# A change to a kernel

A Trainium2 kernel in raw Bass. Each change is traced through the code before it is run; then its result is given, and at the end why.

## The inputs

From the reference program:

~~~python
D_MODEL = 1024
BATCH = 1
SEQ = 512
DEPTH = 1
CHUNK = 64
Q_BLOCK = 128
MEM_TOKENS = 256
D_MIX = D_MODEL
RWKV_HEAD = 64
RWKV_WIDTH = D_MIX // 2
RWKV_HEADS = RWKV_WIDTH // RWKV_HEAD
DECAY_LORA = 64
AAA_LORA = 64
GATE_LORA = 128
RWKV_COLS = 3 * RWKV_WIDTH + DECAY_LORA + AAA_LORA + GATE_LORA
GN_EPS = 64e-5
DIFF_WIDTH = D_MIX - RWKV_WIDTH
DIFF_HEADS = 4
DIFF_VDIM = DIFF_WIDTH // DIFF_HEADS
DIFF_QKDIM = DIFF_VDIM // 2
DIFF_COLS = 3 * DIFF_WIDTH
D_IN_TOTAL = RWKV_COLS + DIFF_COLS
MEM_HEADS = 4
MEM_HEAD_DIM = D_MODEL // MEM_HEADS
D_FF = 4 * D_MODEL
RMS_EPS = 1e-5
NEG_INF = -1e30
DEPTH_2 = 2
HEAD_DIM = 128
EPS = 1e-6
N_HEADS_A = 4
A_WIDTH = N_HEADS_A * HEAD_DIM
IDX_HEADS = 8
IDX_DIM = 64
IDX_TOPK_MAX = 256
N_HEADS_B = 4
GLA_DK = 64
GLA_DV = 128
GLA_GATE_RANK = 16
GLA_TAU = 16.0
B_WIDTH = N_HEADS_B * GLA_DV
N_HEADS_C = 8
C_WIDTH = N_HEADS_C * HEAD_DIM
SB_QBLOCK = 128
ROPE_THETA = 500000.0
ROPE_FRACTION = 4
D_FF_2 = 4 * D_MODEL
def setup_inputs(seed=0):
    out = dict(first_inputs(seed))
    for name, value in second_inputs(seed + 1).items():
        if name != "x":
            out[name + "_2"] = value
    return out
def setup_inputs(seed=0):
    import zlib
    import numpy as np
    out = dict(_drawn_inputs(seed))
    spreads = {}
    factors = {'a0': 2.705,
     'k_k': 2.719,
     'lnx_b': 4.222,
     'norm_mem_w': 6.081,
     'norm_src_w': 4.614,
     'gq_a_2': 8.0,
     'gk_a_2': 8.0,
     'g_gla_2': 6.909,
     'gq_c_2': 8.0,
     'gk_c_2': 8.0}
    for name, (base, spread) in spreads.items():
        noise = np.random.default_rng([zlib.crc32(name.encode()), seed]).standard_normal(out[name].shape)
        drawn = base * np.exp(spread * noise) if base else spread * noise
        out[name] = __import__('jax').numpy.asarray(drawn.astype(out[name].dtype))
    for name, factor in factors.items():
        out[name] = (out[name] * factor).astype(out[name].dtype)
    return out
~~~

## The kernel

This version passes the check below. Parts that the changes do not touch are left out, as marked.

~~~python
from contextlib import ExitStack
import math
import numpy as np
import concourse.bass as bass
from concourse import mybir
F32 = mybir.dt.float32
F32R = mybir.dt.float32r
ACT = mybir.ActivationFunctionType
ALU = mybir.AluOpType
AX = mybir.AxisListType
LN_EXP = "natural_log_exp_and_others"
P = 128
S = 512
# ... lines 14 to 68 left out
def constants():
# ... lines 70 to 79 left out
    def rope(name, head, width):
        rot = width // 4
        half = rot // 2
        inv = np.power(500000.0, -np.arange(half, dtype=np.float32) * 2.0 / rot).astype(np.float32)
        ang = t.astype(np.float32)[None, :] * inv[:, None]
        cos, sin, m = np.ones((P, S)), np.zeros((P, S)), np.zeros((P, P))
        for base in range(0, P, width):
            for j in range(half):
                cos[base + j] = cos[base + half + j] = np.cos(ang[j])
                sin[base + j] = sin[base + half + j] = np.sin(ang[j])
                m[base + half + j, base + j] = -1.0
                m[base + j, base + half + j] = 1.0
# ... lines 92 to 121 left out
        self.sems, self.own, self.n, self.latest = sems, own, {}, None
    def inc(self, name=None):
        name = name or self.own
        self.n[name] = self.n.get(name, 0) + 1
        self.latest = (self.sems[name], self.n[name])
        return self.sems[name], 1
def build(nc, x_d, mem_d, w_d, c_d, v_d, out_d):
    ctx = ExitStack()
    with ctx:
# ... lines 131 to 144 left out
        AR, AR_PARTS = sb_both("AR", [P, NA, S])
# ... lines 146 to 148 left out
        PB = [ctx.enter_context(nc.psum_tensor(f"PB{i}", [P, S], F32)) for i in range(8)]
        names = ["w_used", "w_round", "w_split", "x_hi", "x_lo", "vt_ev", "vt_tr", "hid_sq", "hid_hi", "half_h", "act_step",
# ... lines 151 to 159 left out
                 "idx_acc", "a_sq", "a_mm", "a_rs", "a_sc", "lv_d", "lv_e", "lv_in", "lvl_mm", "lvl_ev", "g_eb", "g_ed",
                 "gla_out", "g_ede", "ke_in", "ke_tr", "ke_ev", "kv2_mm", "sh_ev", "go_mm", "go_sq", "go_nm", "go_ln", "go_rs",
                 "go_ev", "c_sq", "c_nm", "c_rs", "c_sc", "c_rln", "c_abs", "c_exp", "c_l", "c_nl", "c_la", "c_prob"]
        sems = {n: ctx.enter_context(nc.semaphore(n)) for n in names}
# ... lines 164 to 189 left out
        MAPS = {"diff": 2, "mem": 1, "A": 1, "C": 0}
        BASE, EXPB, s0, e0 = {}, {}, 0, 0
        for a in STEPS:
            BASE[a], EXPB[a] = s0, e0
            s0 += len(STEPS[a])
            e0 += len(STEPS[a]) * MAPS[a]
        PIPE = 3
        N_MIX, N_SRC, N_MEM, N_MLP, N_FINAL, N_FFN0, N_MIX1, N_FFN1 = range(8)
        RES = {N_MEM: 0, N_MLP: 8, N_FINAL: 16, N_FFN0: 24, N_MIX1: 32, N_FFN1: 40, None: 48}
        RSN = (N_MLP, N_FFN0, N_FFN1)
        RS_DONE = {N_MIX: 1, N_SRC: 2, N_MEM: 3, N_MLP: 4, N_FFN0: 5, N_MIX1: 6, N_FFN1: 7}
        SQ_USE = {N_MLP: 0, N_FFN0: 1, N_MIX1: 2, N_FFN1: 3}
        LAMP, LAME, NLAM, SUBW, KA1 = SM[:, 0:2], SM[:, 2:4], SM[:, 4:5], SM[:, 5:6], SM[:, 6:10]
        ECH = SM[:, 16:48].rearrange("p (a c) -> p a c", c=8)
        def nmax(i, m=0, n=1):
            return SM[:, 48 + 2 * (i % 4) + m:48 + 2 * (i % 4) + m + n]
        def psum_of(i, m=0, n=1):
            return SM[:, 56 + 2 * (i % 4) + m:56 + 2 * (i % 4) + m + n]
        def recip(i, m=0, n=1):
            return SM[:, 64 + 2 * (i % 4) + m:64 + 2 * (i % 4) + m + n]
        def tile(t):
            return slice(t * P, (t + 1) * P)
        def pk(a, n=1, w=None):
            return AR[:, a:a + n, :].rearrange("p a (h n) -> p (a h) n", n=w)
        AQ_, BQ_, TU_, X_, L_ = ((41, 43), (45, 47), (49, 21), 51, (52, 53))
        TOKA, TOKB, TOKK, TOKV = ([pk(a, 1, 128) for a in ab] for ab in ((54, 63), (55, 56), (57, 58), (59, 60)))
        BP, KP = pk(61, 1, 128), pk(62, 1, 128)
        TA, W1, SA, P1 = pk(39, 1, 64), pk(40, 1, 128), pk(18, 1, 128), pk(20, 1, 128)
        GS = [pk(a, 1, 128) for a in (15, 16, 17)]
        TG = pk(19, 1, 128)
        def sub(plane, half, n):
            return AR[64 * half:64 * half + 64, plane, 64 * n:64 * n + 64]
        mview = AR[:, 0:8, :].rearrange("p a (b m) -> p (a b) m", m=MEM)
        MT, MN = mview[:, 0:8, :], mview[:, 8:16, :]
        MK = AR[:, 8:12, :].rearrange("p a (b m) -> p (a b) m", m=MEM)
        MV = AR[:, 19:23, :].rearrange("p (t a) n -> p t (a n)", t=2)
        MNH = arr(40, 44).rearrange("p a (b m) -> p (a b) m", m=MEM)
        MNL = arr(4, 8).rearrange("p a (b m) -> p (a b) m", m=MEM)
        MQ, MO = AR[:, 48:56, :], AR[:, 40:48, :]
        MPR, MPT = AR[:, 32:34, :], AR[:, 34:36, :]
        SPLITS = {"mix": [53, 54, 55, 56, 57, 59, 60, 58], "src": None, "out": range(24, 32), "mem": range(24, 32),
                  "mo": range(0, 8), "mlp0": range(48, 56), "ab": [34, 56, 57, 58, 59, 60, 61, 62],
                  "oab": range(18, 26), "mlp1": range(40, 48), "c": range(48, 56), "oc": range(8, 16),
                  "mlp2": range(40, 48)}
        ORDER = {"oab": (4, 5, 6, 7, 0, 1, 2, 3)}
        def k_order(x):
            return ORDER.get(x, range(KT))
        SPLIT_NO = {name: n for n, name in enumerate(SPLITS)}
        def x_full(x, k):
            return MN[:, k, :] if x == "src" else MO[:, k, :] if x == "mo" else CQ[:, k, :] if x == "oc" else HN[:, k, :]
        def x_hi(x, k):
            return MNH[:, k, :] if x == "src" else arr(SPLITS[x][k], SPLITS[x][k] + 1)[:, 0, :]
        def x_lo(x, k):
            plane = 40 + k if x == "mo" else k if x == "oc" else 48 + k if x == "mlp1" else None
            return MNL[:, k, :] if x == "src" else HNR[:, k, :] if plane is None else arr(plane, plane + 1)[:, 0, :]
        IQ, IK, MISC = AR[:, 0:4, :], AR[:, 4, :], AR[:, 47, :]
        QA, KA, VA = AR[:, 6:10, :], AR[:, 10:14, :], AR[:, 14:18, :]
        GQ, GK, GV, OG = AR[:, 18:20, :], AR[:, 20:22, :], AR[:, 22:26, :], AR[:, 26:30, :]
        SCORE, RLU, T1 = AR[:, 30:34, :], AR[:, 35:37, :], AR[:, 37, :]
        WORK, EQ = AR[:, 35, :], AR[:, 36, :]
        ACC1, ACC2, FSQ1, FSQ2 = AR[:, 35, :], AR[:, 36, :], AR[:, 37:39, :], AR[:, 39:41, :]
        FLN, RS1, FMS, RSAB = AR[:, 41, :], AR[:, 42, :], AR[:, 43, :], AR[:, 63, :]
        COSI, SINI = AR[:, 5, :], AR[:, 30, :]
        SQA, RA, GB = AR[:, 38:40, :], AR[:, 40:42, :], AR[:, 42:44, :]
        GE = [AR[:, 44:46, :], AR[:, 46:48, :]]
        GQE, GKE, ATT = AR[:, 48:50, :], AR[:, 50:52, :], AR[:, 52:56, :]
        GEB, GED = AR[:, 0:2, :], AR[:, 2:4, :]
        GKT = AR[:, 38:40, :].rearrange("p a (t n) -> p (a t) n", n=256)
        GSH = AR[:, 40:42, :].rearrange("p a (t n) -> p (a t) n", n=256)
        GSQ = AR[:, 44:48, :]
        APR, APT = AR[:, 35:37, :], AR[:, 38:40, :]
        IW = SM[:, 80:112].rearrange("p (t h) -> p t h", h=8)
        TOP = SM[:, 112:120]
        NGT = SM[:, 120:121]
        GQS, GCS = SM[:, 121:122], SM[:, 122:123]
        RSTOK, GFM = SM[:, 124:128], SM[:, 128:136]
        VT = {"diff": 0, "mem": 4, "ab": 12, "c": 20}
        EV2 = 50
        EV3 = EV2 + 13
        QK_AT, V_AT = range(10, 26, 2), range(11, 26, 2)
        EVD = {i: n + 1 for n, i in enumerate([*range(5, 10), *QK_AT, *range(26, 30)])}
        LEVELS = [None, 1, 2, 4, 8, 16, 32, 64]
        LEVEL_AT = {11 + 2 * l: l for l in range(8)}
        INDEX_STEPS = [(t, h) for t in range(1, TT) for h in range(8)]
        def v_plane(n):
            return VA[:, n, :] if n < 4 else GV[:, n - 4, :]
        def rope_plane(j):
            return IQ[:, j, :] if j < 4 else IK if j == 4 else QA[:, j - 5, :] if j < 9 else KA[:, j - 9, :]
        CQ, CK, CV = AR[:, 0:8, :], AR[:, 8:16, :], AR[:, 16:24, :]
        CL, CN, CPR = (AR[:, a:a + 4, :] for a in (24, 28, 32))
        CR, CSQ, CRS = (AR[:, a:a + 2, :] for a in (36, 38, 40))
        CPT = AR[:, 42:46, :]
        C_ROUNDS = range(-4, 19)
        def PT_of(name):
            return {"diff": PT, "mem": MPT, "A": APT}[name]
        block = ctx.enter_context(nc.Block())
        @block.sync
        def _(sp):
            sp.dma_start(C[:, 0:FIRST_CONSTS], c_d[:, 0:FIRST_CONSTS]).then_inc(sems["c_in"], 16)
            for k in range(0, KT, 2):
                sp.dma_start(H[:, k:k + 2, :], x_d[:, k:k + 2, :]).then_inc(x_in[k // 2], 16)
            for j in range(RING):
                sp.dma_start(W[:, j, :], w_d[j, :, :]).then_inc(slot_loaded[j], 16)
            sp.dma_start(C[:, FIRST_CONSTS:], c_d[:, FIRST_CONSTS:]).then_inc(sems["c_rest"], 16)
            for u in range(RING, STREAM_UNITS):
                sp.wait_ge(sems["w_split"], u - RING + 1)
                sp.dma_start(W[:, u % RING, :], w_d[FETCH[u], :, :]).then_inc(slot_loaded[u % RING], 16)
            for k in range(KT):
                sp.wait_ge(sems["norm_h"], RES[None] + k + 1)
                sp.dma_start(out_d[:, k, :], H[:, k, :]).then_inc(sems["stored"], 16)
            sp.wait_ge(sems["stored"], 16 * KT)
        @block.gpsimd
        def _(pool):
            pool.wait_ge(sems["c_in"], 16)
            for u in range(STREAM_UNITS):
                pool.wait_ge(slot_loaded[u % RING], 16 * (u // RING + 1))
                if u >= 2:
                    pool.wait_ge(sems["w_used"], u - 1)
                w = W[:, u % RING, :]
                pool.tensor_scalar(WH[:, u % 2, :], w, 1.0, 1.0, ALU.mult, ALU.mult).then_inc(sems["w_round"], 1)
                pool.wait_ge(sems["w_round"], u + 1)
                pool.tensor_tensor(WL[:, u % 2, :], w, WH[:, u % 2, :].bitcast(F32), ALU.subtract)\
                    .then_inc(sems["w_split"], 1)
        @block.scalar
        def _(act):
            A = Count(sems, "act_step")
            ends = [0]
            def end_stage():
                ends[0] += 1
                act.drain().then_inc(sems["stage"], 1)
                act.wait_ge(sems["stage"], 3 * ends[0])
            def f(out, in_, func, **k):
                return act.activation(out, in_, func, **k)
            def rstd(n, eps, w=S):
                act.wait_ge(sems["norm_ms"], n + 1)
                f(LN[:, 0:w], PB[4][:, 0:w], ACT.Ln, scale=1.0 / 1024, bias=sc(eps)).then_inc(*A.inc())
                act.wait_ge(*A.latest)
                f(RS[:, 0:w], LN[:, 0:w], ACT.Exp, scale=-0.5).then_inc(*A.inc("norm_rs"))
            def split_residual(n, x, w, sq, acc):
                for k in range(KT):
                    act.wait_ge(sems["norm_h"], RES[n] + k + 1)
                    f(x_hi(x, k), H[:, k, :], ACT.Copy, scale=w(k)).then_inc(*A.inc("x_hi"))
                    if k >= 3:
                        act.wait_ge(sems["sq_used"], 6 * SQ_USE[n] + k - 2)
                    f(sq[:, k % 2, :] if k else acc, H[:, k, :], ACT.Square).then_inc(*A.inc("norm_sq"))
            def round_plane(x, k):
                f(x_hi(x, k), x_full(x, k), ACT.Copy).then_inc(*A.inc("x_hi"))
            def round_x(x, norm=None):
                for k in range(KT):
                    if norm is not None:
                        act.wait_ge(sems["norm_out"], norm * KT + k + 1)
                    f(x_hi(x, k), x_full(x, k), ACT.Copy).then_inc(*A.inc("x_hi"))
            def used(name, i):
                act.wait_ge(sems["w_used"], UNIT[name] + i + 1)
            act.preload_act_table_set("natural_log")
            act.dma_start(V[:, :], v_d).then_inc(sems["v_in"], 16)
            act.wait_ge(sems["c_in"], 16)
            act.wait_ge(sems["v_in"], 16)
            for k in range(KT):
                if k % 2 == 0:
                    act.wait_ge(x_in[k // 2], 16)
                f(SQ[:, k, :], H[:, k, :], ACT.Square).then_inc(*A.inc("norm_sq"))
            rstd(N_MIX, "eps1")
            act.wait_ge(sems["lam_mm"], 1)
            f(LAME, PB[7][:, 0:2], ACT.Exp).then_inc(*A.inc("lam_exp"))
            round_x("mix", N_MIX)
            for m in range(14):
                used("rwkv_lora", m)
                f(PX[:, m, 1:PW], PB[m % 4][:, :], ACT.Copy).then_inc(*A.inc("ev_act"))
                if m == 5:
                    act.wait_ge(sems["lora_in"], 2)
                    f(PX[0:64, LORA, 1:PW], PX[0:64, LORA, 1:PW], ACT.Tanh).then_inc(*A.inc())
                    f(PX[:, GD, 1:PW], PX[:, GD, 1:PW], ACT.Sigmoid).then_inc(*A.inc("sig_ready"))
            for p in range(4):
                act.wait_ge(sems["prep_mm"], p + 1)
                f(SIG[:, p, :], PB[4 + p][:, :], ACT.Sigmoid, bias=vec("w0", p, p + 1)).then_inc(*A.inc("prep_act"))
            for p in range(4):
                act.wait_ge(sems["prep_mm"], 4 + p + 1)
                f(AG[:, p, :], PB[4 + p][:, :], ACT.Sigmoid, bias=vec("a0", p, p + 1)).then_inc(*A.inc("prep_act"))
            for p in range(4):
                act.wait_ge(sems["prep_mm"], 8 + p + 1)
                f(GT[:, p, :], PB[4 + p][:, :], ACT.Copy).then_inc(*A.inc("prep_act"))
            for m in range(4):
                used("diff_q", m)
                f(DQ[:, m, :], PB[(14 + m) % 4][:, :], ACT.Copy, scale=0.125).then_inc(*A.inc("ev_act"))
            for p in range(4):
                act.wait_ge(sems["kkln_in"], p + 1)
                f(CS[:, p, :], CS[:, p, :], ACT.Ln).then_inc(*A.inc())
            act.wait_ge(*A.latest)
            for p in range(4):
                f(CS[:, p, :], CS[:, p, :], ACT.Exp, scale=-0.5, bias=sc("kkb")).then_inc(*A.inc("kk_rs"))
            for m in range(4):
                used("diff_k", m)
                f(DK[:, m, :], PB[(18 + m) % 4][:, :], ACT.Copy).then_inc(*A.inc("ev_act"))
            for p in range(4):
                act.wait_ge(sems["cs_ready"], p + 1)
                f(SIG[:, p, :], SIG[:, p, :], ACT.Exp, scale=-DEC).then_inc(*A.inc("exp_ready"))
                if p >= 2:
                    act.wait_ge(sems["exp_used"], p - 1)
                f(TMP[:, p % 2, :], CS[:, p, :], ACT.Exp, scale=DEC).then_inc(*A.inc("exp_ready"))
                f(CS[:, p, :], CS[:, p, :], ACT.Exp, scale=-DEC).then_inc(*A.inc("exp_ready"))
            for m in range(5):
                if m < 4:
                    used("diff_v", m)
                    f(DV[:, m, :], PB[(22 + m) % 4][:, :], ACT.Copy).then_inc(*A.inc("vt_ev"))
                if m:
                    act.wait_ge(sems["vt_tr"], VT["diff"] + m)
                    f(DV[:, m - 1, :], PB[4 + (m - 1) % 2][:, :], ACT.Copy).then_inc(*A.inc("ev_act"))
            def tr_evac(name, j, n, bank=0):
                b = BASE[name]
                act.wait_ge(sems["tr_mm"], b + j + 1)
                if j >= 2:
                    act.wait_ge(sems["pv_mm"], b + j - 1)
                f(PT_of(name)[:, j % 2, 0:n * P], PB[bank][:, 0:n * P], ACT.Copy).then_inc(*A.inc("tr_ev"))
            steps = STEPS["diff"]
            for i in range(len(steps) + PIPE + 2):
                if i < len(steps):
                    w = (steps[i][1] + 1) * P
                    act.wait_ge(sems["sc_max"], i + 1)
                    if i >= 2:
                        act.wait_ge(sems["tr_mm"], i - 1)
                    f(PR1[:, i % 2, 0:w], PB[4 + 2 * (i % 2)][:, 0:w], ACT.Exp, bias=nmax(i, 0), accum_out=psum_of(i, 0))\
                        .then_inc(*A.inc("sc_exp"))
                    f(PR2[:, i % 2, 0:w], PB[5 + 2 * (i % 2)][:, 0:w], ACT.Exp, bias=nmax(i, 1), accum_out=psum_of(i, 1))\
                        .then_inc(*A.inc("sc_exp"))
                if 2 <= i < len(steps) + 2:
                    tr_evac("diff", i - 2, steps[i - 2][1] + 1)
                j = i - PIPE
                if 0 <= j < len(steps) and steps[j][1] == TT - 1:
                    h = steps[j][0]
                    act.wait_ge(sems["pv_mm"], j + 1)
                    if h:
                        act.wait_ge(sems["on_mm"], h)
                    f(OSQ, PB[2 + h % 2][:, :], ACT.Square).then_inc(*A.inc("on_sq"))
                j = i - PIPE - 1
                if 0 <= j < len(steps) and steps[j][1] == TT - 1:
                    h = steps[j][0]
                    act.wait_ge(sems["on_mm"], h + 1)
                    if h:
                        act.wait_ge(sems["on_out"], h)
                    f(OLN, PB[1][:, :], ACT.Ln, scale=1.0 / P, bias=sc("eps1")).then_inc(*A.inc())
                    act.wait_ge(*A.latest)
                    f(OLN, OLN, ACT.Exp, scale=-0.5).then_inc(*A.inc("on_rs"))
            end_stage()
            def tokens_ev(t, n, bank):
                act.wait_ge(sems["ch_tr"], 4 * t + n + 1)
                f((TOKA, TOKV, TOKB, TOKK)[n][t % 2], PB[bank][:, :].rearrange("p (a n) -> p a n", n=P), ACT.Copy)\
                    .then_inc(*A.inc("ch_trev"))
            def level_ev(t, l):
                act.wait_ge(sems["lv_tu"], 5 * t + l + 1)
                if l < 4:
                    f(AR[:, TU_[t % 2], :], PB[1][:, :], ACT.Copy).then_inc(*A.inc("lv_tev"))
                f(AR[:, TU_[t % 2] + 1, :], PB[2][:, :], ACT.Copy).then_inc(*A.inc("lv_uev"))
            def y_evict(t):
                act.wait_ge(sems["y_mm"], t + 1)
                for c in range(2):
                    o = t * P + 64 * c
                    f(HN[:, 0:4, o:o + 64], PB[5 + c][:, 0:256].rearrange("p (a n) -> p a n", n=64), ACT.Copy).then_inc(*A.inc("y_ev"))
            for n in range(4):
                tokens_ev(0, n, (7, 3, 7, 5)[n])
            for t in range(TT):
                level_ev(t, 0)
                level_ev(t, 1)
                if t < 3:
                    tokens_ev(t + 1, 0, 7)
                level_ev(t, 2)
                if t:
                    y_evict(t - 1)
                level_ev(t, 3)
                if t < 3:
                    for n in range(1, 4):
                        tokens_ev(t + 1, n, (7, 3, 7, 5)[n])
                act.wait_ge(sems["p1_mm"], t + 1)
                f(P1, PB[6][:, :].rearrange("p (a n) -> p a n", n=P), ACT.Copy).then_inc(*A.inc("p1_ev"))
                level_ev(t, 4)
                act.wait_ge(sems["ta_mm"], t + 1)
                for c in range(2):
                    f(TA[:, 4 * c:4 * c + 4, :], PB[4 + c][:, 0:256].rearrange("p (a n) -> p a n", n=64), ACT.Copy)\
                        .then_inc(*A.inc("ta_ev"))
                act.wait_ge(sems["w1_mm"], t + 1)
                f(W1, PB[2][:, :].rearrange("p (a n) -> p a n", n=P), ACT.Copy, scale=-1.0).then_inc(*A.inc("w1_ev"))
            y_evict(TT - 1)
            act.dma_start(MT, mem_d).then_inc(sems["mem_in"], 16)
            act.preload_act_table_set("natural_log")
            for p in range(4):
                act.wait_ge(sems["gn_c"], p + 1)
                f(SIG[:, p, :], HN[:, p, :], ACT.Square).then_inc(*A.inc("gn_sq"))
            for p in range(4):
                act.wait_ge(sems["gn_mm"], 4 + p + 1)
                f(SIG[:, p, :], PB[4 + p][:, :], ACT.Ln, scale=1.0 / 64, bias=sc("gn")).then_inc(*A.inc("gn_ln"))
            act.wait_ge(*A.latest)
            for p in range(4):
                f(SIG[:, p, :], SIG[:, p, :], ACT.Exp, scale=-0.5).then_inc(*A.inc("gn_rs"))
            act.preload_act_table_set("natural_log")
            act.wait_ge(sems["mem_in"], 16)
            for k in range(KT):
                f(SQ[:, k, 0:MEM], MT[:, k, :], ACT.Square).then_inc(*A.inc("norm_sq"))
            rstd(N_SRC, "eps1", MEM)
            round_x("src", N_SRC)
# ... lines 489 to 493 left out
            act.preload_act_table_set("natural_log")
# ... lines 495 to 536 left out
            def mlp(n):
                for half in range(2):
                    done = 32 * n + 16 * half
# ... lines 540 to 553 left out
            act.preload_act_table_set(LN_EXP)
# ... lines 555 to 566 left out
            def scaled_tokens(dst, bank):
                for t in range(TT):
                    ins = f(dst[:, tile(t)], PB[bank][:, tile(t)], ACT.Copy, scale=RSTOK[:, t:t + 1])
# ... lines 570 to 577 left out
            for i in range(30):
# ... lines 579 to 584 left out
                if i < 5 or i in V_AT:
                    dst = IQ[:, i, :] if i < 4 else IK if i == 4 else v_plane(V_AT.index(i))
                    act.wait_ge(sems["w_used"], UNIT["i_q"] + i + 1)
                    f(dst, PB[i % 2][:, :], ACT.Copy).then_inc(*A.inc("ev_act" if i < 5 else "vt_ev"))
# ... lines 589 to 591 left out
                if i == 7:
                    for p in range(2):
                        act.wait_ge(sems["gate_in"], p + 1)
                        f(GE[1][:, p, :], GE[0][:, p, :], ACT.Abs).then_inc(*A.inc())
                    act.wait_ge(*A.latest)
                    f(GE[1], GE[1], ACT.Exp, scale=-1.0).then_inc(*A.inc())
                    act.wait_ge(*A.latest)
                    f(GE[1], GE[1], ACT.Ln, bias=sc("one")).then_inc(*A.inc("gate_ln"))
# ... lines 600 to 615 left out
                if i in LEVEL_AT and LEVEL_AT[i] < 7:
                    l = LEVEL_AT[i] + 1
                    act.wait_ge(sems["lv_d"], l)
                    f(GE[l % 2], GE[l % 2], ACT.Abs).then_inc(*A.inc())
                    act.wait_ge(*A.latest)
                    f(GE[l % 2], GE[l % 2], ACT.Exp, scale=-1.0 / 16).then_inc(*A.inc("lv_e"))
# ... lines 622 to 634 left out
            act.preload_act_table_set(LN_EXP)
# ... lines 636 to 668 left out
            act.preload_act_table_set(LN_EXP)
# ... lines 670 to 682 left out
            for r in C_ROUNDS:
# ... lines 684 to 714 left out
                if r % 2 == 0 and hd < 8:
                    for c, x in enumerate((CQ, CK)):
# ... lines 717 to 740 left out
        def _(dve):
# ... lines 742 to 747 left out
            def tt(out, a, b, op):
                return dve.tensor_tensor(out, a, b, op)
# ... lines 750 to 764 left out
            def scale_out(n, src, w, width=S, x=None):
                dve.wait_ge(sems["norm_rs"], RS_DONE[n])
                for k in range(KT):
                    stt(x_full(x, k) if x else src(k), src(k), vec(w, k, k + 1), RS[:, 0:width], ALU.mult, ALU.mult)\
# ... lines 769 to 796 left out
            def hidden(n, half):
                done = 32 * n + 16 * half
                up = UNIT[f"up{n}{'ab'[half]}"]
                if half == 0:
# ... lines 801 to 885 left out
            for i in range(len(steps) + PIPE + 2):
                if i < len(steps):
# ... lines 888 to 893 left out
                    for m, pb in enumerate(banks):
# ... lines 895 to 920 left out
            def pair_mask(name):
                o = CO[name][0]
                return C[:, o:o + P].rearrange("p (k n) -> p k n", k=2).unsqueeze(2).to_broadcast([P, 2, 4, 64])
            eye8 = cst("eye64").unsqueeze(1).to_broadcast([P, 8, 64])
            eye24 = cst("eye64").unsqueeze(1).unsqueeze(1).to_broadcast([P, 2, 4, 64])
            def decays(t):
                ech = ECH[:, :, 2 * t:2 * t + 2].unsqueeze(3).to_broadcast([P, 4, 2, 64])
                for src, dst in ((AG[:, :, tile(t)], BP), (PX[:, K0:K0 + 4, 1 + t * P:1 + (t + 1) * P], KP)):
                    tt(dst.rearrange("p a (c n) -> p a c n", n=64), src.rearrange("p a (c n) -> p a c n", n=64), ech, ALU.mult)\
                        .then_inc(*D.inc("ch_in"))
            def masked(t, name, plane, banks, mask):
                dve.wait_ge(sems[name + "_mm"], t + 1)
                for q in range(2):
                    tt(quads(AR[:, plane + q, :], 2), quads(PB[banks[q]][:, :], 2), pair_mask(mask), ALU.mult)\
                        .then_inc(*D.inc(name + "_ev"))
            def first_inverse(t):
                dve.wait_ge(sems["tu_mm"], t + 1)
                dst = [AR[:, TU_[t % 2]:TU_[t % 2] + 2, 256 * q:256 * q + 256].rearrange("p k (e n) -> p k e n", n=64) for q in range(2)]
                for q in range(2):
                    tt(dst[q], quads(PB[5 + q][:, :], 2), pair_mask("m_low0"), ALU.mult).then_inc(*D.inc())
                dve.wait_ge(*D.latest)
                for q in range(2):
                    tt(dst[q], eye24, dst[q], ALU.subtract).then_inc(*D.inc("tu_in"))
            def lower(t, l):
                dve.wait_ge(sems["aq_ev"], 2 * t + 2)
                m = cst("m_up", 64 * l, 64 * l + 64).unsqueeze(1).unsqueeze(1).to_broadcast([P, 2, 4, 64])
# ... lines 947 to 952 left out
            def fade(c):
                tt(TG, GS[c % 3], ECH[:, :, c:c + 1].to_broadcast([P, 4, P]), ALU.mult).then_inc(*D.inc())
# ... lines 955 to 1009 left out
            scale_out(N_SRC, lambda k: MT[:, k, :], "norm_src", MEM, x="src")
# ... lines 1011 to 1077 left out
            def evict(i):
                dst, s_ = ((MISC, 1.0) if i == 5 else (GQ[:, i - 6, :], 0.125) if i < 8 else (GK[:, i - 8, :], 1.0) if i < 10 else
                           (rope_plane(5 + QK_AT.index(i)), 1.0) if i in QK_AT else (OG[:, i - 26, :], 1.0))
                dve.wait_ge(sems["w_used"], UNIT["i_q"] + i + 1)
                stt(dst, PB[i % 2][:, :], s_, RSAB, ALU.mult, ALU.mult).then_inc(*D.inc("ev_dve"))
# ... lines 1083 to 1089 left out
                    final_scale(2 * j)
                    final_scale(2 * j + 1)
                if j == 4:
                    dve.wait_ge(sems["iw_tr"], 1)
                    ts(IW, PB[2][:, :].rearrange("p (t n) -> p t n", n=P)[:, :, 32:40], 8 ** -0.5, None, ALU.mult, None)\
                        .then_inc(*D.inc("iw_ev"))
            evict(7)
            for p in range(2):
                dve.wait_ge(sems["gate_mm"], p + 1)
                ts(GE[0][:, p, :], PB[4 + p][:, :], vec("b_gate", p, p + 1), None, ALU.add).then_inc(*D.inc("gate_in"))
            dve.wait_ge(sems["gate_ln"], 1)
            stt(GB, GE[0], 0.0, GE[1], ALU.min, ALU.subtract).then_inc(*D.inc())
            dve.wait_ge(*D.latest)
            for p in range(2):
                dve.tensor_tensor_scan(GE[0][:, p, :], cst("reset128"), GB[:, p, :], 0.0, ALU.mult, ALU.add).then_inc(*D.inc())
            dve.wait_ge(*D.latest)
            dve.tensor_copy(GB, GE[0]).then_inc(*D.inc("gb_ready"))
            def rel(l, dst):
                s = LEVELS[l]
                g = GB.rearrange("p a (g n) -> p (a g) n", n=2 * s)
                tt(dst.rearrange("p a (g n) -> p (a g) n", n=2 * s), g, g[:, :, s - 1:s].to_broadcast([P, 1024 // (2 * s), 2 * s]),
                   ALU.subtract).then_inc(*D.inc("lv_d"))
            dve.wait_ge(*D.latest)
            rel(1, GE[1])
            rel(2, GE[0])
            for n, (t, h) in enumerate(INDEX_STEPS):
                w = (t + 1) * P
                if n % 6 == 0 and n < 18:
                    evict(8 + n // 6)
                dve.wait_ge(sems["idx_r"], n + 1)
                if h == 0:
                    ts(SCORE[:, t, 0:w], RLU[:, n % 2, 0:w], IW[:, t, h:h + 1], None, ALU.mult, None).then_inc(*D.inc("idx_acc"))
                else:
                    dve.wait_ge(*D.latest)
                    stt(SCORE[:, t, 0:w], RLU[:, n % 2, 0:w], IW[:, t, h:h + 1], SCORE[:, t, 0:w], ALU.mult, ALU.add)\
                        .then_inc(*D.inc("idx_acc"))
            dve.wait_ge(*D.latest)
            for t in range(1, TT):
                w = (t + 1) * P
                tt(SCORE[:, t, w - 64:w], SCORE[:, t, w - 64:w], cst("chunk_bias"), ALU.add).then_inc(*D.inc())
            dve.wait_ge(sems["idx_mm"], 24)
            b3 = GB.rearrange("p a (t n) -> p (a t) n", n=P)
            tt(GED.rearrange("p a (t n) -> p (a t) n", n=P), b3[:, :, P - 1:P].to_broadcast([P, 8, P]), b3, ALU.subtract)\
                .then_inc(*D.inc("g_ed"))
            def a_scale(j):
                x = rope_plane(5 + j)
                dve.wait_ge(sems["a_rs"], j + 1)
                stt(x, x, GQS if j < 4 else vec("gk_a"), RA[:, j % 2, :], ALU.mult, ALU.mult).then_inc(*D.inc("a_sc"))
            def topk_round(t, n):
                w = (t + 1) * P
                src = SCORE[:, t, 0:w] if n == 0 else WORK[:, 0:w]
                dve.wait_ge(*D.latest)
                dve.max(TOP, src).then_inc(*D.inc())
                dve.wait_ge(*D.latest)
                if n < 15:
                    dve.match_replace(WORK[:, 0:w], TOP, src, -3.0e38).then_inc(*D.inc())
                else:
                    topk_end(t)
            def topk_end(t):
                w = (t + 1) * P
                s = SCORE[:, t, 0:w]
                thr = TOP[:, 7:8]
                ts(EQ[:, 0:w], s, thr, None, ALU.is_equal).then_inc(*D.inc())
                ts(s, s, thr, None, ALU.is_gt).then_inc(*D.inc())
                dve.wait_ge(*D.latest)
                dve.tensor_reduce(NGT, s, AX.X, ALU.add).then_inc(*D.inc())
                dve.tensor_tensor_scan(WORK[:, 0:w], cst("ones", 0, 1).to_broadcast([P, w]), EQ[:, 0:w], 0.0, ALU.mult, ALU.add)\
                    .then_inc(*D.inc())
                dve.wait_ge(*D.latest)
                ts(NGT, NGT, -1.0, 128.0, ALU.mult, ALU.add).then_inc(*D.inc())
                dve.wait_ge(*D.latest)
                stt(EQ[:, 0:w], WORK[:, 0:w], NGT, EQ[:, 0:w], ALU.is_le, ALU.mult).then_inc(*D.inc())
                dve.wait_ge(*D.latest)
                tt(s, s, EQ[:, 0:w], ALU.add).then_inc(*D.inc())
                dve.wait_ge(*D.latest)
                ts(s, s, -1.0, -NEG, ALU.add, ALU.mult).then_inc(*D.inc())
            rounds = [(t, n) for t in range(1, TT) for n in range(16)]
            for i in range(11, 27):
                if i in QK_AT:
                    evict(i)
                if i in LEVEL_AT:
                    l = LEVEL_AT[i]
                    mask = cst("gla_mask", 7 * P, 8 * P) if l == 0 else cst("gla_mask", (l - 1) * P, l * P)
                    for n in range(4):
                        dve.wait_ge(sems["lvl_mm"], 4 * l + n + 1)
                        dst, src = (x.rearrange("p (a n) -> p a n", n=P) for x in (ATT[:, n, :], PB[4 + n][:, :]))
                        if l == 0:
                            tt(dst, src, mask.unsqueeze(1).to_broadcast([P, 4, P]), ALU.mult).then_inc(*D.inc("lvl_ev"))
                        else:
                            dve.copy_predicated(dst, mask.bitcast(mybir.dt.uint32).unsqueeze(1).to_broadcast([P, 4, P]), src)\
                                .then_inc(*D.inc("lvl_ev"))
                    if l < 7:
                        dve.wait_ge(sems["lv_e"], l + 1)
                        tt(GQE, GQ, GE[(l + 1) % 2], ALU.mult).then_inc(*D.inc("lv_in"))
                        tt(GKE, GK, GE[(l + 1) % 2], ALU.mult).then_inc(*D.inc("lv_in"))
                    else:
                        dve.wait_ge(sems["g_ede"], 1)
                        tt(GKE, GK, GED, ALU.mult).then_inc(*D.inc("ke_in"))
                        tt(GQE, GQ, GEB, ALU.mult).then_inc(*D.inc("ke_in"))
                    if l + 3 <= 8:
                        dve.wait_ge(sems["lv_in"], 2 * l + 2)
                        if l + 2 > 2:
                            rel(l + 2, GE[l % 2])
                if i - 1 in QK_AT:
                    a_scale(QK_AT.index(i - 1))
                if i - 2 in QK_AT:
                    rope(5 + QK_AT.index(i - 2))
                for t, n in rounds[3 * (i - 11):3 * (i - 11) + 3]:
                    topk_round(t, n)
            evict(26)
            evict(27)
            for t in range(3):
                dve.wait_ge(sems["kv2_mm"], max(t + 1, 2))
                bank, o = (6, 256 * t) if t < 2 else (7, 0)
                dve.wait_ge(sems["g_eb"], 1)
                if t == 0:
                    dve.tensor_copy(GSH[:, 1, :], PB[bank][:, o:o + 256]).then_inc(*D.inc("sh_ev"))
                else:
                    dve.wait_ge(*D.latest)
                    for p in range(2):
                        e = t * P + P - 1
                        stt(GSH[:, t + 1, p * P:(p + 1) * P], GSH[:, t, p * P:(p + 1) * P], GEB[:, p, e:e + 1],
                            PB[bank][:, o + p * P:o + (p + 1) * P], ALU.mult, ALU.add)\
                            .then_inc(*D.inc("sh_ev" if p else None))
            evict(28)
            evict(29)
            for h in range(4):
                dve.wait_ge(sems["go_rs"], h + 1)
                stt(HN[:, 4 + h, :], PB[4 + h][:, :], vec("g_gla"), GSQ[:, h, :], ALU.mult, ALU.mult).then_inc(*D.inc("go_ev"))
            dve.wait_ge(*D.latest)
            for h in range(4):
                tt(HN[:, 4 + h, :], HN[:, 4 + h, :], OG[:, h, :], ALU.mult).then_inc(*D.inc("gla_out"))
            steps = STEPS["A"]
            for i in range(len(steps) + 1):
                if i < len(steps):
                    h, t = steps[i]
                    w = (t + 1) * P
                    dve.wait_ge(sems["sc_mm"], BASE["A"] + i + 1)
                    pb = PB[i % 2]
                    if t == 0:
                        tt(pb[:, 64:P], pb[:, 64:P], cst("chunk_bias"), ALU.add).then_inc(*D.inc())
                    else:
                        tt(pb[:, 0:w], pb[:, 0:w], SCORE[:, t, 0:w], ALU.add).then_inc(*D.inc())
                    dve.wait_ge(*D.latest)
                    rd(nmax(i), pb[:, 0:w], ALU.max, negate=True).then_inc(*D.inc("sc_max"))
                if i:
                    j = i - 1
                    w = (steps[j][1] + 1) * P
                    dve.wait_ge(sems["sc_exp"], EXPB["A"] + j + 1)
                    dve.reciprocal(recip(j), psum_of(j)).then_inc(*D.inc())
                    dve.wait_ge(*D.latest)
                    ts(APR[:, j % 2, 0:w], APR[:, j % 2, 0:w], recip(j), None, ALU.mult).then_inc(*D.inc("prob"))
                j = i - PIPE - 1
                if i < 4:
                    rest("oab", 4 + i, i)
                elif j >= 0 and steps[j][1] == TT - 1:
                    rest("oab", steps[j][0], 4 + steps[j][0])
            rest("oab", 3, 7)
            split_residual(N_FFN0, "out_ab", lambda k: k % 4, "mlp1", lambda k: vec("g_ffn0", k, k + 1), RL, ACC)
            mlp(1)
            split_residual(N_MIX1, "down1b", lambda k: 6 + k % 2, "c", lambda k: vec("g_mix1", k, k + 1), RL, ACC, 2)
            steps = STEPS["C"]
            def c_scale(c, h):
                x = (CQ, CK)[c][:, h, :]
                dve.wait_ge(sems["c_rs"], 2 * h + c + 1)
                stt(x, x, (GCS, vec("gk_c"))[c], CRS[:, c, :], ALU.mult, ALU.mult).then_inc(*D.inc("c_sc"))
            def c_evict(c, h):
                dve.wait_ge(sems["w_used"], UNIT["c_in"] + c_unit(h, c) + 1)
                tt((CQ, CK)[c][:, h, :], PB[2 + c][:, :], RS, ALU.mult).then_inc(*D.inc("c_ev"))
            def stick(i):
                t = steps[i][1]
                w = (t + 1) * P
                z = PB[4 + i % 3]
                nl, rc, la = CL[:, i % 4, 0:w], CR[:, i % 2, 0:w], CN[:, i % 4, 0:w]
                dve.wait_ge(sems["c_l"], i + 1)
                if i >= 4:
                    dve.wait_ge(sems["c_prob"], i - 3)
                stt(la, z[:, 0:w], 0.0, nl, ALU.max, ALU.add).then_inc(*D.inc("c_nl"))
# ... lines 1268 to 1270 left out
                dve.tensor_tensor_scan(rc[:, ::-1], cst("ones", 0, 1).to_broadcast([P, w]), la[:, ::-1], 0.0, ALU.mult, ALU.add)\
# ... lines 1272 to 1296 left out
        def _(pe):
# ... lines 1298 to 1363 left out
            def to_tokens(bank, src, n, ev, tiles=TT):
                pe.wait_ge(sems["vt_ev"], n + 1)
                take(bank)
                for t in range(tiles):
                    last = tr(PB[bank][:, tile(t)], src(t))
# ... lines 1369 to 1381 left out
            def first_unit(bank, x, u, norm=None):
                take(bank)
                pe.wait_ge(sems["w_split"], u + 1)
                for wi, xi in ((0, 0), (1, 0), (0, 1)):
                    for n, k in enumerate(k_order(x)):
# ... lines 1387 to 1479 left out
            def tokens(t, n, bank):
# ... lines 1481 to 1483 left out
                for p in range(4):
                    src = (alpha(p, t), px(V0 + p, t), BP[:, p, :], KP[:, p, :])[n]
                    last = tr(PB[bank][:, tile(p)], src)
                last.then_inc(*T.inc("ch_tr"))
                free[bank] = ("ch_trev", 4 * t + n + 1)
            def chunk_products(t, name, banks, ev, *kinds):
                take(banks[0])
                take(banks[1])
                for e in range(4):
                    for k, (lhs, rhs, swap) in enumerate(kinds):
                        for c in range(2):
                            half = 1 - c if swap else c
                            for q in range(2):
                                r, o = slice(64 * q, 64 * q + 64), 256 * k + 64 * e
                                last = mm(PB[banks[q]][64 * half:64 * half + 64, o:o + 64], lhs(e, t)[r, 64 * c:64 * c + 64],
# ... lines 1499 to 1591 left out
            def y_chunk(t):
# ... lines 1593 to 1595 left out
                for e in range(4):
                    for i, (x, plane) in enumerate(((SA, AQ_[t % 2]), (TOKV[t % 2], BQ_[t % 2]))):
# ... lines 1598 to 1671 left out
            project(8, 0, "ev_act", "src", width=MEM, evbase=evb)
            project(8, 0, "norm_h", "out", evbase=RES[N_MEM])
            for m in range(9):
                if m < 8:
                    project(1, m, "vt_ev", "src", first=False, width=MEM, evbase=VT["mem"] + m)
# ... lines 1677 to 1720 left out
            def mlp(n, nxt):
                x = f"mlp{n}"
                for half in range(2):
                    done = 32 * n + 16 * half
                    up, down = UNIT[f"up{n}{'ab'[half]}"], UNIT[f"down{n}{'ab'[half]}"]
                    def up_unit(i, j):
                        if half == 0 and isinstance(i, int) and j == 0:
# ... lines 1728 to 1732 left out
                        if done and not (half == 0 and isinstance(i, int)) or not isinstance(i, int):
                            pe.wait_ge(sems["relu"], i * 4 + (done + j - 3))
                        elif half == 0:
# ... lines 1736 to 1742 left out
                    def down_unit(i, m, g):
                        w = weights(i * 4 + (down + 2 * m + g), g)
                        if g == 0 and not isinstance(i, int):
                            if half == 0:
# ... lines 1747 to 1749 left out
                        elif g == 0 and half:
# ... lines 1751 to 1776 left out
            for i in range(30):
# ... lines 1778 to 1815 left out
                if i in LEVEL_AT:
                    l = LEVEL_AT[i]
                    if l:
                        pe.wait_ge(sems["lv_in"], 2 * l)
                    else:
                        pe.wait_ge(sems["ev_dve"], EVD[9])
                    for n in range(4):
# ... lines 1823 to 1825 left out
                        for e in range(4):
                            t, p = 2 * th + e // 2, e % 2
                            k_, q_ = (GK, GQ) if l == 0 else (GKE, GQE)
                            last = mm(PB[4 + n][:, tile(e)], k_[r, p, tile(t)], q_[r, p, tile(t)])
                            if e == 3:
                                last.then_inc(*T.inc("lvl_mm"))
# ... lines 1832 to 1837 left out
                if i == 26:
                    pe.wait_ge(sems["ke_in"], 2)
                    for n in range(2):
                        take(4 + n)
                        for e in range(4):
                            t, p = 2 * n + e // 2, e % 2
                            last = tr(PB[4 + n][:, tile(e)], GKE[:, p, tile(t)])
# ... lines 1845 to 1860 left out
                if i == 28:
                    for h in range(4):
                        take(4 + h)
                        for t in range(TT):
                            th, e = t // 2, 2 * (t % 2) + h // 2
                            mm(PB[4 + h][:, tile(t)], GV[:, h, tile(t)], ATT[:, 2 * (h % 2) + th, tile(e)],
                               start=t == 0, stop=t == 0, skip_group_check=True)
                    pe.wait_ge(sems["sh_ev"], 3)
                    for h in range(4):
                        r = slice(64 * (h % 2), 64 * (h % 2) + 64)
                        for t in range(1, TT):
                            last = mm(PB[4 + h][:, tile(t)], GSH[r, t, P * (h // 2):P * (h // 2) + P], GQE[r, h // 2, tile(t)],
# ... lines 1873 to 1978 left out
def stream(i):
# ... lines 1980 to 1999 left out
    for n, (up, down) in enumerate(((i["w_up"][0], i["w_down"][0]), (i["w_up_2"][0], i["w_down_2"][0]),
                                    (i["w_up_2"][1], i["w_down_2"][1]))):
        f = up.shape[1] // 2
        for half in range(2):
            parts[f"up{n}{'ab'[half]}"] = up[:, half * f:(half + 1) * f]
            parts[f"down{n}{'ab'[half]}"] = down[half * f:(half + 1) * f]
# ... lines 2006 to 2009 left out
def vectors(i):
# ... lines 2011 to 2029 left out
    for n, key in enumerate(("lam_q1", "lam_q2", "lam_k1", "lam_k2")):
# ... lines 2031 to 2052 left out
~~~

## The check

Each version is built for the chip and then run in the instruction-level simulator with its race detector on. The run must end, and the outputs must be finite and agree with the reference within bounds. A version can fail by a data race, a semaphore race, a deadlock, NaN or inf, wrong values, a read of memory that it has not written, or a refusal by the build. The simulator fills memory that was never written with NaN and refuses most reads of bytes that still belong to an earlier tile.

## Change 1, to the kernel above

~~~diff
--- before.py
+++ after.py
@@ -270,6 +270,7 @@
         EVD = {i: n + 1 for n, i in enumerate([*range(5, 10), *QK_AT, *range(26, 30)])}
         LEVELS = [None, 1, 2, 4, 8, 16, 32, 64]
         LEVEL_AT = {11 + 2 * l: l for l in range(8)}
+        LEVEL_ORDER = (0, 2, 1, 3)
         INDEX_STEPS = [(t, h) for t in range(1, TT) for h in range(8)]
         def v_plane(n):
             return VA[:, n, :] if n < 4 else GV[:, n - 4, :]
@@ -1170,18 +1171,25 @@
                 if i in LEVEL_AT:
                     l = LEVEL_AT[i]
                     mask = cst("gla_mask", 7 * P, 8 * P) if l == 0 else cst("gla_mask", (l - 1) * P, l * P)
-                    for n in range(4):
-                        dve.wait_ge(sems["lvl_mm"], 4 * l + n + 1)
-                        dst, src = (x.rearrange("p (a n) -> p a n", n=P) for x in (ATT[:, n, :], PB[4 + n][:, :]))
+                    for x, n in enumerate(LEVEL_ORDER):
+                        dve.wait_ge(sems["lvl_mm"], 4 * l + x + 1)
                         if l == 0:
+                            dst, src = (v.rearrange("p (a n) -> p a n", n=P) for v in (ATT[:, n, :], PB[4 + n][:, :]))
                             tt(dst, src, mask.unsqueeze(1).to_broadcast([P, 4, P]), ALU.mult).then_inc(*D.inc("lvl_ev"))
                         else:
-                            dve.copy_predicated(dst, mask.bitcast(mybir.dt.uint32).unsqueeze(1).to_broadcast([P, 4, P]), src)\
+                            size = LEVELS[l]
+                            dst, src = (v.rearrange("p (a g h n) -> p a g h n", a=4, h=2, n=size)[:, :, :, 1, :]
+                                        for v in (ATT[:, n, :], PB[4 + n][:, :]))
+                            some = mask.bitcast(mybir.dt.uint32).rearrange("p (g h n) -> p g h n", h=2, n=size)[:, :, 1, :]
+                            dve.copy_predicated(dst, some.unsqueeze(1).to_broadcast([P, 4, 64 // size, size]), src)\
                                 .then_inc(*D.inc("lvl_ev"))
                     if l < 7:
                         dve.wait_ge(sems["lv_e"], l + 1)
-                        tt(GQE, GQ, GE[(l + 1) % 2], ALU.mult).then_inc(*D.inc("lv_in"))
-                        tt(GKE, GK, GE[(l + 1) % 2], ALU.mult).then_inc(*D.inc("lv_in"))
+                        for dst, src, half in ((GQE, GQ, 1), (GKE, GK, 0)):
+                            size = LEVELS[l + 1]
+                            d_, s_, e_ = (v if l == 0 else v.rearrange("p a (g h n) -> p (a g) h n", h=2, n=size)[:, :, half, :]
+                                          for v in (dst, src, GE[(l + 1) % 2]))
+                            tt(d_, s_, e_, ALU.mult).then_inc(*D.inc("lv_in"))
                     else:
                         dve.wait_ge(sems["g_ede"], 1)
                         tt(GKE, GK, GED, ALU.mult).then_inc(*D.inc("ke_in"))
~~~

### Trace

1. Hunks.
   - Hunk 1 adds the tuple `LEVEL_ORDER = (0, 2, 1, 3)`. It allocates nothing.
   - Hunk 2a changes the VectorE loop in `if i in LEVEL_AT`. It walks `enumerate(LEVEL_ORDER)` and waits on `lvl_mm` by position `x`, but addresses `ATT[:, n, :]` and `PB[4 + n]` by value `n`.
   - Hunk 2b narrows `copy_predicated` to the `h = 1` columns of each 2·size block.
   - Hunk 2c narrows the `GQE`/`GKE` products to half 1 and half 0, except at `l == 0`.
   - The PE block has no hunk.

2. Are the views in 2b well formed? `PB[4 + n][:, :]` is [128, 512].
   - With a=4, h=2, n=size, g is 64 // size. For l=1 the size is 1 and g is 64. For l=4 the size is 8 and g is 8. For l=7 the size is 64 and g is 1.
   - After index 1 on h, the shape is [128, 4, 64//size, size]. The mask slice has 128 columns, which become [128, g, size], then unsqueezed and broadcast to the same shape.
   - Each operand has three free dims after the partition. The SBUF page of the Trainium skill describes an operand as a 4-D tensor layout with partitions taken from dim 0, and that fits.
   - The source is one PSUM tensor, while the mask and destination are in SBUF. The output is fp32 in SBUF, so no narrow PSUM write arises.

3. Are the views in 2c well formed? `GQE`, `GQ` and `GE[...]` are [128, 2, 512]. The group view merges a and g at constant stride 2·size, because plane stride 512 equals g·2·size. At l=0 nothing is sliced. At l=1 the next size is 2, giving [128, 256, 2], and at l=6 it is 64, giving [128, 8, 64]. All three operands match in shape.

4. Does halving leave unwritten bytes for TensorE?
   - At l=0 the full planes of `GQE` and `GKE` are written for level 1, before PE passes `pe.wait_ge(sems["lv_in"], 2 * l)` with value 2.
   - At l=1..6 the other halves keep older finite products. At l=7 the `else` branch rewrites both planes fully from `GED` and `GEB`.
   - So no NaN enters from this source.

5. Do the stale halves reach the result?
   - The matmul `mm(PB[4 + n][:, tile(e)], k_[r, p, tile(t)], q_[r, p, tile(t)])` puts keys on partitions and queries on columns.
   - Each output element depends on one key column and one query column, so stale ones stay confined. The predicated copy takes only query columns in the second half, which are freshly computed.
   - A level mask should select first-half keys for those columns. `rel` subtracts the value at position s−1, the last first-half position, which agrees with that pairing.
   - The contents of `gla_mask` are left out. Nothing printed contradicts the pairing.

6. Do the `lv_in` counts hold? The loop still increments twice per level, in order `GQE` then `GKE`. VectorE's `dve.wait_ge(sems["lv_in"], 2 * l + 2)` before `rel(l + 2, ...)` is met at 2 for l=0, 8 for l=3 and 12 for l=5. `lvl_ev` still rises four times per level.

7. Does position x on VectorE match what PE has finished?
   - PE prints `for n in range(4):`, writes `PB[4 + n][:, tile(e)]` for e=0..3, and at e==3 does `last.then_inc(*T.inc("lvl_mm"))`. Its order is banks 4, 5, 6, 7.
   - At l=0, `lvl_mm` 1 means PB[4] is done, 2 means PB[5], 3 means PB[6] and 4 means PB[7].
   - VectorE trips:
     - x=0, n=0 waits for 1 and reads PB[4]: covered.
     - x=1, n=2 waits for 2 and reads PB[6]: PB[6] needs 3, so it is not covered.
     - x=2, n=1 waits for 3 and reads PB[5]: covered.
     - x=3, n=3 waits for 4 and reads PB[7]: covered.
   - A middle trip at l=3, x=1 waits for 14 while PB[6] needs 15. The last, at l=7, x=1, waits for 30 while PB[6] needs 31.

8. Might another wait on VectorE cover PB[6]?
   - At i=11 the earlier instruction is `evict(11)`, which waits `w_used` at `UNIT["i_q"] + 12`. Where that projection stands relative to the PE level code is in the left-out lines 1778 to 1815 or after.
   - For odd i from 11 to 25, `evict(i)` precedes the level block in the VectorE loop. If its projection is issued before the level matmuls, the wait says nothing about them.
   - At l=4 the earlier `lv_in`-gated order also matters. PE needs `lv_in` 8, which VectorE gives only at the end of level 3, at i=17. Between that and the level 4 reads lie `a_scale`, `rope`, the top-k rounds and `evict(19)`. None of the printed waits names PE's n=2 group.
   - The placement of the projection is unseen, but the old code waited separately for each of the four counts, which suggests the groups are awaited while still in progress.

9. Might lines 1823 to 1825 alter PE's bank order? The printed header is `range(4)` and the target is `PB[4 + n]`. `ATT` use at i=28, `ATT[:, 2 * (h % 2) + th, tile(e)]`, fits n = 2·(row half) + th. `LEVEL_ORDER` is new and appears only in the VectorE block, so PE keeps 0, 1, 2, 3.

10. What does the uncovered read meet? At `lvl_mm` = 2, PE is free to be issuing the four matmuls into PB[6] while VectorE reads all 512 columns of it.
    - The PSUM page says a TensorE write and a VectorE read on one bank and quadrant at once raise `PSUM_COLLISION`, and its rule is to guard by bank with a semaphore.
    - Timing may let PE finish first, since the n=0 VectorE instruction takes a while. That is not an ordering, and a detector that follows semaphores sees none.

11. Does the reversed evacuation order hurt as well? PE's refill of banks 4 to 7 for level l+1 waits `lv_in` 2·(l+1), which VectorE issues after all four evacuations. For l=7, the i=26 transposes wait `ke_in` 2, likewise after them. The write-after-read side is closed.

12. Weighing. The view changes and stale halves hold up. The mismatch between wait position and bank recurs at every level, first at l=0, x=1 on PB[6], where TensorE's writes and the VectorE read have no order between them. Wrong values would need unlucky timing, while the missing order exists on every schedule. The forecast is a data race on PB[6], with some doubt for the unseen placement of the projection.

Verdict before the run: it fails with a data race (chance of passing: 5 in 100).

### Result

The version failed with a data race.

~~~text
PsumBankConflict: PSUM bank conflict (core 0): DVE READ(PB6) and the earlier PE WRITE(PB6) both use PSUM bank 6, partitions 0-31, and nothing orders them: the earlier instruction is PE instruction #5555 and engine DVE is only synchronized with PE instructions through #5551.
Prior Instruction I-13382 :  PE Matmult out=[dt.float32@PB6_set+384:[[512, 128], [1, 128]]] in=[dt.float32@AR_set+2107008:[[32768, 64], [1, 128]], dt.float32@AR_set+2108032:[[32768, 64], [1, 128]]] start_tensor_calc=True stop_tensor_calc=True tile_size=(64, 128) tile_position=(64, 0)  update:S[lvl_mm]++1
Current Instruction I-6073 : DVE TensorTensor wait:S[lvl_mm]>=2 out=[dt.float32@AR_set+27648:[[32768, 128], [1, 512]]] in=[dt.float32@PB6_set:[[512, 128], [1, 512]], dt.float32@C_set+5256:[[5704, 128], [0, 4], [1, 128]]] op=AluOpType.mult  update:S[lvl_ev]++1
~~~

## Trying a fix

Step 7 found this. At l=0, x=1, n=2, the message's DVE read waits `lvl_mm`>=2, synchronizing only through PE #5551. PE #5555, writing PB6 at +384, carries the third increment. The wait must count bank n, so n replaces x.

~~~diff
--- before.py
+++ after.py
@@ -1172,6 +1172,6 @@
                     l = LEVEL_AT[i]
                     mask = cst("gla_mask", 7 * P, 8 * P) if l == 0 else cst("gla_mask", (l - 1) * P, l * P)
-                    for x, n in enumerate(LEVEL_ORDER):
-                        dve.wait_ge(sems["lvl_mm"], 4 * l + x + 1)
+                    for n in LEVEL_ORDER:
+                        dve.wait_ge(sems["lvl_mm"], 4 * l + n + 1)
                         if l == 0:
                             dst, src = (v.rearrange("p (a n) -> p a n", n=P) for v in (ATT[:, n, :], PB[4 + n][:, :]))
~~~

VectorE keeps the order 0, 2, 1, 3 but waits for 1, 3, 2, 4 plus 4 * l, so every bank is covered and `lv_in` still follows all four groups. The smaller wait after 3 is already met. `lvl_ev` now counts bank 6 before bank 5, and a left-out release that relies on that count is the main risk, though `lv_in` and `ke_in` protect the refills. The narrowed views and the unseen masks are the remaining doubt. Chance of passing: 86 in 100.

The patched version passed the check.

The pass confirms that waiting on `4 * l + n + 1` orders each bank read after its group. The half-width copies and products ran in it too, though no run tested them alone; the patched version was not run on a chip. The patch cures the fault and keeps the 0, 2, 1, 3 order. The forecast's `lvl_ev` risk was a guess at left-out lines.

## Why change 1 failed

The rule comes from the PSUM page of the Trainium skill: accesses by two engines to one bank and quadrant must be ordered, and a semaphore guard by bank is the simple form. Before the change the position in the loop and `n` were equal, so each wait counted its own bank's group. A chip is exposed too: an overlap raises `PSUM_COLLISION` and corrupts the read, and a read that is merely too early takes old data.

The trace in hindsight. The forecast was right, and step 7 decided it by the true cause.

Step 8 is false in "For odd i from 11 to 25, `evict(i)` precedes the level block". `QK_AT` is `range(10, 26, 2)`, so those evictions fall on even i, while levels fall on odd i. There is no `evict(11)` at i = 11. Its "`evict(19)`" should be `evict(18)`.

Step 9 leaned on left-out lines. The failing run settles its bank order and step 8's doubt about a covering wait, for l = 0. Step 5 rested on the unseen contents of `gla_mask`. The patched version keeps the half-width copies and products and passed, which agrees with steps 2 to 5 without showing the mask itself.

To carry over. When a consumer loop is reordered while its semaphore wait counts by position, check each trip: unless something else, such as another wait, already orders the two accesses, the count awaited must be at least the count at which that PSUM bank is finished.
